# A change to a kernel

A Trainium2 kernel in raw Bass. Each change is traced through the code before it is run; then its result is given, and at the end why.

## The inputs

From the reference program:

~~~python
D_MODEL = 1024
BATCH = 1
SEQ = 2048
DEPTH = 1
CHUNK = 64
Q_BLOCK = 128
N_MIXERS = 3
D_FF = 4 * D_MODEL
EPS = 1e-6
A_HEADS = 8
A_HEAD_DIM = D_MODEL // (2 * A_HEADS)
A_V_DIM = 2 * A_HEAD_DIM
POOL_WINDOWS = (2, 4, 8, 16)
POOL_GROUP = D_MODEL // len(POOL_WINDOWS)
C_HEADS = 8
C_HEAD_DIM = D_MODEL // C_HEADS
C_KV_HEADS = 2
IDX_HEADS = 8
IDX_DIM = 64
TOPK_MAX = 256
C_SPLIT_SIZES = (C_HEADS * C_HEAD_DIM, C_KV_HEADS * C_HEAD_DIM, C_KV_HEADS * C_HEAD_DIM,
                 IDX_HEADS * IDX_DIM, IDX_DIM, IDX_HEADS)
C_IN = sum(C_SPLIT_SIZES)
kernel_name = "hybrid_diffattn_pool_dsa_trunk"
_drawn_inputs = setup_inputs
def setup_inputs(seed: int = 0) -> dict:
    key = jax.random.key(seed)
    ks = jax.random.split(key, 24)
    f32 = jnp.float32
    nA, nB, nC = _n_layers_of(0), _n_layers_of(1), _n_layers_of(2)
    def w(k, shape, fan_in, gain=1.0):
        return jax.random.normal(k, shape, f32) * (gain * fan_in ** -0.5)
    def g(k, shape):
        return 1.0 + 0.02 * jax.random.normal(k, shape, f32)
    def lam(k, shape):
        return 0.1 * jax.random.normal(k, shape, f32)
    return {
        "x": jax.random.normal(ks[0], (BATCH, SEQ, D_MODEL), f32),
        "norm1_g": g(ks[1], (DEPTH, D_MODEL)),
        "norm2_g": g(ks[2], (DEPTH, D_MODEL)),
        "a_w_in": w(ks[3], (nA, D_MODEL, 3 * D_MODEL), D_MODEL),
        "a_q_norm_g": g(ks[4], (nA, A_HEAD_DIM)),
        "a_k_norm_g": g(ks[5], (nA, A_HEAD_DIM)),
        "a_lambda_q1": lam(ks[6], (nA, A_HEAD_DIM)),
        "a_lambda_k1": lam(ks[7], (nA, A_HEAD_DIM)),
        "a_lambda_q2": lam(ks[8], (nA, A_HEAD_DIM)),
        "a_lambda_k2": lam(ks[9], (nA, A_HEAD_DIM)),
        "a_subln_g": g(ks[10], (nA, A_V_DIM)),
        "a_w_out": w(ks[11], (nA, A_HEADS * A_V_DIM, D_MODEL), A_HEADS * A_V_DIM, 0.5),
        "b_w_group": w(ks[12], (nB, len(POOL_WINDOWS), POOL_GROUP, POOL_GROUP), POOL_GROUP),
        "b_scale": g(ks[13], (nB, D_MODEL)),
        "c_w_in": w(ks[14], (nC, D_MODEL, C_IN), D_MODEL),
        "c_q_norm_g": g(ks[15], (nC, C_HEAD_DIM)),
        "c_k_norm_g": g(ks[16], (nC, C_HEAD_DIM)),
        "c_w_out": w(ks[17], (nC, C_HEADS * C_HEAD_DIM, D_MODEL), C_HEADS * C_HEAD_DIM, 0.5),
        "mlp_w1": w(ks[18], (DEPTH, D_MODEL, D_FF), D_MODEL),
        "mlp_w2": w(ks[19], (DEPTH, D_FF, D_MODEL), D_FF, 0.5),
    }
def setup_inputs(seed=0):
    import zlib
    import numpy as np
    out = dict(_drawn_inputs(seed))
    spreads = {}
    factors = {'norm1_g': 3.651,
     'norm2_g': 4.854,
     'a_q_norm_g': 7.743,
     'a_k_norm_g': 6.673,
     'a_lambda_q1': 5.427,
     'a_lambda_k2': 8.0,
     'a_subln_g': 6.43}
    for name, (base, spread) in spreads.items():
        noise = np.random.default_rng([zlib.crc32(name.encode()), seed]).standard_normal(out[name].shape)
        drawn = base * np.exp(spread * noise) if base else spread * noise
        out[name] = __import__('jax').numpy.asarray(drawn.astype(out[name].dtype))
    for name, factor in factors.items():
        out[name] = (out[name] * factor).astype(out[name].dtype)
    return out
~~~

## The kernel

This version passes the check below. Parts that the changes do not touch are left out, as marked.

~~~python
from contextlib import ExitStack
import concourse.bass as bass
from concourse import mybir
F32 = mybir.dt.float32
F32R = mybir.dt.float32r
BF16 = mybir.dt.bfloat16
ACT = mybir.ActivationFunctionType
ALU = mybir.AluOpType
AX = mybir.AxisListType
P = 128
S, D, DFF = 2048, 1024, 4096
H, DH = 8, 64
HD = 2 * DH
NT = S // P
KT = D // P
HALF = KT // 2
BANK = 512
TPB = BANK // P
# ... lines 19 to 30 left out
def late_banks(j):
    return bank_order(j)[len(early_banks(j)):]
# ... lines 33 to 44 left out
FIRST, MIDDLE, LAST, END = "first", "middle", "last", "end"
def turn_order(kind):
    order = []
    for j in range({END: 1}.get(kind, NT)):
        qk = [("qk", j - 1)] if kind in ((FIRST, MIDDLE) if j else (MIDDLE, LAST)) else []
        p = [("p", j - 1, n) for n in range(banks_of_tile(j - 1))] if kind != FIRST or j else []
        order += p[:1] + qk + p[1:] if j else qk + p
    return order
# ... lines 53 to 57 left out
def attention_steps(nc, x, norm1_g, w_in, q_g, k_g, lambdas, w_out, o_dram, u_t, w_out_raw, w_out_hi, w_out_lo):
    with ExitStack() as ctx:
# ... lines 60 to 71 left out
        k_hi = sb("k_hi", [P, 2, S], F32R)
        k_lo = sb("k_lo", [P, 2, S], F32R)
# ... lines 74 to 89 left out
        g_k = sb("g_k", [P, 1])
# ... lines 91 to 117 left out
        turn = ps("turn", [P, 2, BANK])
# ... lines 119 to 134 left out
        q_hi_set, k_hi_set, q_lo_set, k_lo_set = (
            sem("q_hi_set"), sem("k_hi_set"), sem("q_lo_set"), sem("k_lo_set"))
# ... lines 137 to 161 left out
        def act_split_weights(act, hp, pieces=range(4)):
            if positive(hp):
                act.wait_ge(proj_half, hp * 2 * NT)
            for n in pieces:
                act.wait_ge(w_loaded[n % 2], (hp * 2 + n // 2 + 1) * 48)
                act.activation(w_piece(w_hi, n), raw_piece(n), ACT.Copy).then_inc(w_hi_set, 1)
        def low_weights(engine, hp, n):
            engine.wait_ge(w_hi_set, hp * 4 + n + 1)
            engine.tensor_tensor(w_piece(w_lo, n), raw_piece(n), w_piece(w_hi, n).bitcast(F32), ALU.subtract)\
                .then_inc(w_lo_set[n % 2], 1)
        def act_split_u(act, hp, j, half):
# ... lines 173 to 176 left out
            act.activation(u_hi[:, kts, :], u_t[:, t, kts, :], ACT.Copy).then_inc(u_hi_set, 1)
        def pool_split_u(pool, hp, j, half):
# ... lines 179 to 181 left out
            pool.tensor_tensor(u_lo[:, kts, :], u_t[:, t, kts, :], u_hi[:, kts, :].bitcast(F32), ALU.subtract)\
                .then_inc(u_lo_set, 1)
        def pe_project(pe, hp, j, half):
            n = hp * NT + j
            if half == 0 and positive(n):
                pe.wait_ge(qkv_kept, n)
            if j == 0:
                for slot in range(2):
                    pe.wait_ge(w_lo_set[slot], hp * 2 + 1 + half)
            pe.wait_ge(u_lo_set, 2 * n + half + 1)
            for kt in range(half * HALF, (half + 1) * HALF):
                for a, w in ((u_hi, w_hi), (u_hi, w_lo), (u_lo, w_hi)):
                    last = pe.matmul(proj[:, 0:3 * HD], a[:, kt, :], w[:, kt, :],
                                     start=(kt == 0 and a is u_hi and w is w_hi),
                                     stop=(kt == KT - 1 and a is u_lo))
            last.then_inc(proj_half, 1)
        def act_keep_qkv(act, hp, j):
# ... lines 199 to 203 left out
            act.activation(qkv[:, j % 2, :], proj[:, 0:3 * HD], ACT.Copy).then_inc(qkv_kept, 1)
        def act_square_qk(act, hp, j):
            n = hp * NT + j
            act.wait_ge(qkv_kept, n + 1)
            if positive(n):
                act.wait_ge(qk_summed, n)
            act.activation(qk_sq[:, :], qkv[:, j % 2, 0:2 * HD], ACT.Square, scale=DH ** -0.5)\
               .then_inc(qk_squared, 1)
        def act_v(act, hp, j):
            t = NT - 1 - j % NT
            if not (isinstance(hp, int) and hp == 0):
                act.wait_ge(pv_done, (hp - 1) * GROUPS + group_index(j, banks_of_tile(j)))
            act.activation(v_s[:, t, 0:HD], qkv[:, j % 2, 2 * HD:3 * HD], ACT.Copy).then_inc(v_hi_set, 1)
        def low_v(engine, hp, j):
            t, n = NT - 1 - j % NT, hp * NT + j
            engine.wait_ge(v_hi_set, n + 1)
            engine.tensor_tensor(v_s[:, t, HD:2 * HD], qkv[:, j % 2, 2 * HD:3 * HD],
                                 v_s[:, t, 0:HD].bitcast(F32), ALU.subtract).then_inc(v_lo_set, 1)
        def dve_sum_qk(dve, hp, j):
            n = hp * NT + j
            dve.wait_ge(qk_squared, n + 1)
            if positive(n):
                dve.wait_ge(qk_var_set, n)
            dve.tensor_reduce(qk_ss[:, :], qk_sq[:, :].rearrange("p (g d) -> p g d", g=4), AX.X, ALU.add)\
               .then_inc(qk_summed, 1)
        def pool_project(pool, hp, j):
            n = hp * NT + j
            pool.wait_ge(qk_summed, n + 1)
            if positive(n):
                pool.wait_ge(qk_rs_set, n)
            pool.tensor_tensor(qk_var[:, :], qk_ss[:, :], eps[:, :], ALU.add).then_inc(qk_var_set, 1)
            pool.wait_ge(qk_var_set, n + 1)
            if positive(n):
                pool.wait_ge(qk_normed, n)
            pool.tensor_tensor(qk_rs[:, :], qk_var[:, :], minus_half[:, :], ALU.pow).then_inc(qk_rs_set, 1)
        def norm_qk(engine, hp, j):
            n = hp * NT + j
            engine.wait_ge(qk_rs_set, n + 1)
            if positive(n):
                engine.wait_ge(qk_turned, n)
            engine.tensor_tensor(
                qk_nat[:, :, :, :],
                qkv[:, j % 2, 0:2 * HD].rearrange("p (g d) -> p g d", g=4).unsqueeze(2)
                .to_broadcast([P, 4, 2, DH]),
                qk_rs[:, :].unsqueeze(2).unsqueeze(3).to_broadcast([P, 4, 2, DH]),
                ALU.mult).then_inc(qk_normed, 1)
        def pe_turn_qk(pe, hp, j, slot):
            n = hp * NT + j
            pe.wait_ge(qk_normed, n + 1)
            for g in range(4):
                last = pe.transpose(turn[:, slot, g * P:(g + 1) * P],
                                    qk_nat[:, g, :, :].rearrange("p a d -> p (a d)"), ident[:, :])
            last.then_inc(qk_turned, 1)
        def turned(slot, g, rows=slice(0, P)):
            return turn[rows, slot, g * 2 * P:(g + 1) * 2 * P].rearrange("p (m r) -> p m r", m=2)
        def act_turned_qk(act, hp, j, slot):
            t, n = NT - 1 - j % NT, hp * NT + j
            rows = slice(t * P, (t + 1) * P)
# ... lines 262 to 279 stand in the diff
                for j in range(2):
                    sp.dma_start(x_in[:, j, :], x[(NT - 1 - j) * P:(NT - j) * P, :]).then_inc(x_loaded[j], 16)
                sp.dma_start(g1_row, norm1_g.to_broadcast([P, D])).then_inc(g1_loaded, 16)
                load_weights(sp, 0, (0, 1))
                with nc.allow_non_contiguous_dma("gains and lambdas, once"):
                    for half in range(2):
                        sp.dma_start(g_q_raw[half * DH:(half + 1) * DH, :], q_g.rearrange("a d -> d a"))\
                          .then_inc(consts_loaded, 16)
                        sp.dma_start(g_k[half * DH:(half + 1) * DH, :], k_g.rearrange("a d -> d a"))\
                          .then_inc(consts_loaded, 16)
                    for n, v in enumerate(lambdas):
                        sp.dma_start(lam_v[:, n, :], v.to_broadcast([P, DH])).then_inc(consts_loaded, 16)
                load_weights(sp, 0, (2, 3))
                for j in range(2, NT):
                    sp.wait_ge(u_normed, j - 1)
                    sp.dma_start(x_in[:, j % 2, :], x[(NT - 1 - j) * P:(NT - j) * P, :])\
                      .then_inc(x_loaded[j % 2], 16)
            @block.gpsimd
            def _(pool):
                pool.memset(ident[:, :], 0.0).then_inc(ident_set, 1)
                pool.wait_ge(ident_set, 1)
                pool.affine_select(out=ident[:, :], in_=ident[:, :], compare_op=ALU.not_equal, fill=1.0,
                                   base=0, pattern=[[-1, P]], channel_multiplier=1).then_inc(ident_set, 1)
                pool.memset(minus_half[:, :], -0.5).then_inc(ident_set, 1)
                pool.memset(eps[:, :], EPS).then_inc(ident_set, 1)
                def x_factor(j):
                    pool.wait_ge(x_squared, j + 1)
                    pool.tensor_tensor(x_var[:, j % 2:j % 2 + 1], x_ss[:, j % 2:j % 2 + 1], eps[:, 0:1], ALU.add)\
                        .then_inc(x_var_set, 1)
                    pool.wait_ge(x_var_set, j + 1)
                    if j >= 2:
                        pool.wait_ge(u_normed, j - 1)
                    pool.tensor_tensor(x_rs[:, j % 2:j % 2 + 1], x_var[:, j % 2:j % 2 + 1],
                                       minus_half[:, 0:1], ALU.pow).then_inc(x_rs_set, 1)
                pool.wait_ge(ident_set, 4)
                x_factor(0)
                x_factor(1)
                low_weights(pool, 0, 0)
                for half in range(2):
                    pool_split_u(pool, 0, 0, half)
                low_weights(pool, 0, 2)
                for j in range(NT):
                    if j + 2 < NT:
                        x_factor(j + 2)
                    if j + 1 < NT:
                        for half in range(2):
                            pool_split_u(pool, 0, j + 1, half)
                    pool_project(pool, 0, j)
            @block.scalar
            def _(act):
                def x_square(j):
                    act.wait_ge(x_loaded[j % 2], 16 * (j // 2 + 1))
                    if j >= 1:
                        act.wait_ge(x_squared, j)
                    if j >= 2:
                        act.wait_ge(x_var_set, j - 1)
                    act.activation(x_junk, x_in[:, j % 2, :], ACT.Square, scale=D ** -0.5,
# ... lines 337 to 361 left out
            def _(dve):
                def u_norm(j):
                    dve.wait_ge(x_rs_set, j + 1)
                    if j >= 2:
                        dve.wait_ge(u_turned, j - 1)
                    dve.scalar_tensor_tensor(u_nat[:, j % 2, :], x_in[:, j % 2, :], x_rs[:, j % 2:j % 2 + 1],
                                             g1_row, ALU.mult, ALU.mult).then_inc(u_normed, 1)
                def u_keep(j):
                    dve.wait_ge(u_turned, j + 1)
                    dve.tensor_copy(u_t[:, NT - 1 - j, :, :].rearrange("p a b -> p (a b)"),
                                    scores[:, 2 * (j % 2):2 * (j % 2) + 2, :].rearrange("p a b -> p (a b)"))\
                       .then_inc(u_kept, 1)
                for par in range(2):
                    dve.memset(o_sum[:, par, :], 0.0).then_inc(o_stored[par], 16)
                dve.wait_ge(g1_loaded, 16)
                u_norm(0)
                u_norm(1)
                u_keep(0)
                low_weights(dve, 0, 1)
                dve.memset(mask_l[:, :], 0.0).then_inc(consts_set, 1)
                dve.memset(mask_r[:, :], 0.0).then_inc(consts_set, 1)
                dve.wait_ge(consts_set, 2)
                dve.memset(mask_l[0:1, 0:DH], 1.0).then_inc(consts_set, 1)
                dve.memset(mask_r[0:1, :], MASKED).then_inc(consts_set, 1)
                dve.wait_ge(consts_loaded, 16 * 8)
                dve.tensor_tensor(lam_w[:, :, :], lam_v[:, 0::2, :], lam_v[:, 1::2, :], ALU.mult)\
                   .then_inc(consts_set, 1)
                dve.tensor_scalar(g_q[:, :], g_q_raw[:, :], SCALE, None, ALU.mult).then_inc(consts_set, 1)
                dve.wait_ge(consts_set, 6)
                dve.tensor_reduce(lam_s[:, :], lam_w[:, :, :], AX.X, ALU.add).then_inc(lam_step, 1)
                dve.wait_ge(lam_step, 2)
                dve.tensor_tensor(lam_d[:, :], lam_e[:, 1:2], lam_e[:, 0:1], ALU.subtract).then_inc(lam_step, 1)
                dve.wait_ge(lam_step, 3)
                dve.tensor_scalar(neg_lam[:, :], lam_d[:, :], LAMBDA_INIT, None, ALU.subtract)\
                   .then_inc(lam_step, 1)
                low_weights(dve, 0, 3)
                for j in range(NT):
                    if j + 1 < NT:
                        u_keep(j + 1)
                    if j:
                        norm_qk(dve, 0, j - 1)
                    if j + 2 < NT:
                        u_norm(j + 2)
                    if j:
                        dve_turned_qk(dve, 0, j - 1, (j - 1) % 2)
                    dve_sum_qk(dve, 0, j)
                    low_v(dve, 0, j)
                norm_qk(dve, 0, NT - 1)
                dve_turned_qk(dve, 0, NT - 1, (NT - 1) % 2)
            @block.tensor
            def _(pe):
                def turn_u(j):
                    pe.wait_ge(u_normed, j + 1)
                    if j >= 2:
                        pe.wait_ge(u_kept, j - 1)
                    for kt in range(KT):
                        last = pe.transpose(scores[:, 2 * (j % 2) + kt // TPB, (kt % TPB) * P:(kt % TPB + 1) * P],
                                            u_nat[:, j % 2, kt * P:(kt + 1) * P], ident[:, :])
# ... lines 420 to 426 stand in the diff
                for j in range(NT):
                    if j + 1 < NT:
                        turn_u(j + 1)
                    for half in range(2):
                        pe_project(pe, 0, j, half)
                    if j:
                        turn_qk(j - 1)
                turn_qk(NT - 1)
        fills = {kind: turn_order(kind) for kind in (FIRST, MIDDLE, LAST, END)}
        assert all(len(fills[kind]) % 2 == 0 for kind in (FIRST, MIDDLE)) and NT % 2 == 0
        fills[END] = ([None] if len(fills[LAST]) % 2 else []) + fills[END]
        def slot_of(kind, what):
            return fills[kind].index(what) % 2
        def wait_slot(pe, h, kind, what):
            at, order = fills[kind].index(what), fills[kind]
            if at < 2 and kind == FIRST:
                return
            if at < 2:
                order = [(w[0], w[1] - NT) + w[2:] for w in fills[LAST if kind == END else MIDDLE][-2:]]
                if kind == END and None in fills[END]:
                    at -= 1
                last = order[at]
            else:
                last = order[at - 2]
# ... lines 451 to 457 stand in the diff
                n = bank_order(j).index(bank)
                if m == 1:
                    pe.wait_ge(exp_done, h * SCORED + score_index(j, 0, n) + 1)
                elif j:
                    before = bank_order(j - 1).index(bank)
# ... lines 463 to 468 stand in the diff
                masked = bank == banks_of(j) - 1
                if masked:
                    pe.matmul(scores[:, bank, width - DH:width], mask_l[:, :], mask_r[:, :],
                              start=True, stop=False, skip_group_check=True)
                pe.matmul(scores[:, bank, 0:width], q, k_hi[:, m, keys], start=not masked, stop=False,
                          skip_group_check=True)
                last = pe.matmul(scores[:, bank, 0:width], q, k_lo[:, m, keys], start=False, stop=True,
                                 skip_group_check=True)
                last.then_inc(scored, 1)
        def dve_max(dve, h, j, m, banks):
            par = j % 2
            for bank in banks:
                n = bank_order(j).index(bank)
                dve.wait_ge(scored, h * SCORED + score_index(j, m, n) + 1)
                dve.tensor_reduce(mx[:, par, m, n:n + 1], scores[:, bank, 0:bank_width(j, bank)], AX.X, ALU.max)\
                   .then_inc(bank_max, 1)
        def dve_bias(dve, h, j, m):
            par, nb = j % 2, banks_of(j)
            dve.wait_ge(bank_max, h * SCORED + score_index(j, m, nb))
            dve.tensor_reduce(bias[:, par, m:m + 1], mx[:, par, m, 0:nb], AX.X, ALU.max, negate=True)\
               .then_inc(bias_set, 1)
        def act_exps(act, h, j, m, banks):
            par = j % 2
            if banks[0] == banks_of(j) - 1:
                act.wait_ge(bias_set, h * 2 * NT + 2 * j + m + 1)
                if m == 0 and positive(h * GROUPS + group_index(j - 1, 0)):
                    act.wait_ge(p_turned, h * GROUPS + group_index(j - 1, 0))
                if m == 1 and positive(h * GROUPS + groups_before(j)):
                    act.wait_ge(combined, h * GROUPS + groups_before(j))
            for bank in banks:
                n, width = bank_order(j).index(bank), bank_width(j, bank)
                dst = (p_all[:, par, :] if m == 0 else p1)[:, bank * BANK:bank * BANK + width]
                act.activation(dst, scores[:, bank, 0:width], ACT.Exp, bias=bias[:, par, m:m + 1],
                               accum_out=z_part[:, par, m, n:n + 1]).then_inc(exp_done, 1)
        def group_columns(j, n):
            bank = bank_order(j % NT)[n]
            return slice(bank * BANK, bank * BANK + bank_width(j % NT, bank))
        def dve_coefficient(dve, h, j):
            par, nb = j % 2, banks_of_tile(j)
            dve.wait_ge(exp_done, h * SCORED + 2 * group_index(j, nb))
            dve.tensor_reduce(z[:, par, :], z_part[:, par, :, 0:nb], AX.X, ALU.add).then_inc(z_summed, 1)
            dve.wait_ge(z_summed, h * NT + j + 1)
            dve.reciprocal(rz[:, par, :], z[:, par, :]).then_inc(z_inverted, 1)
            dve.wait_ge(z_inverted, h * NT + j + 1)
            dve.tensor_scalar(neg_c[:, par:par + 1], z[:, par, 0:1], rz[:, par, 1:2], neg_lam[:, :],
                              ALU.mult, ALU.mult).then_inc(c_set, 1)
        def dve_combine(dve, h, j):
            par = j % 2
            dve.wait_ge(c_set, h * NT + j + 1)
            for bank in bank_order(j % NT):
                cols = slice(bank * BANK, bank * BANK + bank_width(j % NT, bank))
                dve.scalar_tensor_tensor(p_all[:, par, cols], p1[:, cols], neg_c[:, par:par + 1],
                                         p_all[:, par, cols], ALU.mult, ALU.add).then_inc(combined, 1)
        def pe_turn_p(pe, h, kind, j, n):
            bank = bank_order(j % NT)[n]
            pe.wait_ge(combined, h * GROUPS + group_index(j, n) + 1)
            wait_slot(pe, h, kind, ("p", j, n))
            slot = slot_of(kind, ("p", j, n))
            for c in range(bank_width(j % NT, bank) // P):
                at = bank * BANK + c * P
                last = pe.transpose(turn[:, slot, c * P:(c + 1) * P], p_all[:, j % 2, at:at + P], ident[:, :])
            last.then_inc(p_turned, 1)
        def act_turned_p(act, h, kind, j, n):
# ... lines 532 to 536 left out
            act.activation(pt_hi[:, g % 2, 0:width], turn[:, slot_of(kind, ("p", j, n)), 0:width], ACT.Copy)\
               .then_inc(pt_hi_set, 1)
        def dve_turned_p(dve, h, kind, j, n):
# ... lines 540 to 542 left out
            dve.tensor_tensor(pt_lo[:, g % 2, 0:width], turn[:, slot_of(kind, ("p", j, n)), 0:width],
                              pt_hi[:, g % 2, 0:width].bitcast(F32), ALU.subtract).then_inc(pt_lo_set, 1)
        def pe_values(pe, h, j, n):
# ... lines 546 to 552 left out
            for c in range(tiles):
# ... lines 554 to 556 left out
                last = pe.matmul(o_acc[:, 0:HD], pt_lo[:, g % 2, c * P:(c + 1) * P], v[:, 0:HD], start=False,
                                 stop=(n == nb - 1 and c == tiles - 1), skip_group_check=True)
            last.then_inc(pv_done, 1)
        def act_output_low(act, h, j):
            par, a = j % 2, h * NT + j
            act.wait_ge(pv_done, h * GROUPS + group_index(j, banks_of_tile(j)))
            act.wait_ge(z_inverted, a + 1)
            act.activation(o_tmp[:, par, :], o_acc[:, HD:2 * HD], ACT.Copy, scale=rz[:, par, 0:1])\
               .then_inc(o_low_set, 1)
        def dve_output(dve, h, j):
            par, a = j % 2, h * NT + j
            dve.wait_ge(o_low_set, a + 1)
            dve.wait_ge(o_stored[par], 16 * (h * (NT // 2) + j // 2 + 1))
            dve.scalar_tensor_tensor(o_sum[:, par, :], o_acc[:, 0:HD], rz[:, par, 0:1], o_tmp[:, par, :],
                                     ALU.mult, ALU.add).then_inc(o_summed, 1)
        def act_square_output(act, h, j):
            par, a = j % 2, h * NT + j
            act.wait_ge(o_summed, a + 1)
            act.activation(o_tmp[:, par, :], o_sum[:, par, :], ACT.Square, scale=HD ** -0.5,
                           accum_out=o_ss[:, par:par + 1])\
               .then_inc(o_squared, 1)
        def pool_output(pool, h, j):
            par, a = j % 2, h * NT + j
            pool.wait_ge(o_squared, a + 1)
            pool.tensor_tensor(o_var[:, par:par + 1], o_ss[:, par:par + 1], eps[:, 0:1], ALU.add)\
                .then_inc(o_var_set, 1)
            pool.wait_ge(o_var_set, a + 1)
            pool.tensor_tensor(o_rs[:, par:par + 1], o_var[:, par:par + 1], minus_half[:, 0:1], ALU.pow)\
                .then_inc(o_rs_set, 1)
        def act_norm_output(act, h, j):
            par, a = j % 2, h * NT + j
            act.wait_ge(o_rs_set, a + 1)
            act.activation(o_sum[:, par, :], o_sum[:, par, :], ACT.Copy, scale=o_rs[:, par:par + 1])\
               .then_inc(o_normed, 1)
        def store_outputs(sp, h, tiles):
            cols = bass.ds(h * HD if isinstance(h, int) else sp.snap(h * HD), HD)
            for j in tiles:
                t = NT - 1 - j
                sp.wait_ge(o_normed, h * NT + j + 1)
                sp.dma_start(o_dram[t * P:(t + 1) * P, cols], o_sum[:, j % 2, :])\
                  .then_inc(o_stored[j % 2], 16)
        def run_heads(engine, head):
            head(0, FIRST)
            with engine.Fori(1, H - 1) as h:
                head(h, MIDDLE)
            head(H - 1, LAST)
            head(H, END)
        def steps(kind):
            for j in range(2 if kind == END else NT):
                scoring, projecting = kind != END, kind in (FIRST, MIDDLE)
                yield (j, scoring, projecting,
                       projecting if j else kind in (MIDDLE, LAST),
                       kind != FIRST if j == 0 else kind != END,
                       kind != FIRST or j >= 2)
        def pe_head(pe, h, kind):
            for j, scoring, projecting, projected, one_back, two_back in steps(kind):
                order = bank_order(j)
                def turn_qk():
                    wait_slot(pe, h, kind, ("qk", j - 1))
                    pe_turn_qk(pe, h + 1, j - 1, slot_of(kind, ("qk", j - 1)))
                if scoring:
                    pe_scores(pe, h, j, 0, late_banks(j) if j else order[:-1])
                if two_back:
# ... lines 620 to 629 stand in the diff
                    pe_scores(pe, h, j, 1, order)
                if projected and j:
                    turn_qk()
                if projecting:
                    pe_project(pe, h + 1, j, 1)
                if one_back:
                    for n in range(1, banks_of_tile(j - 1)):
                        pe_turn_p(pe, h, kind, j - 1, n)
                        if scoring and n >= 2:
                            pe_scores(pe, h, j + 1, 0, early_banks(j + 1)[n - 2:n - 1])
                        pe_values(pe, h, j - 1, n - 1)
        def act_head(act, h, kind):
            for j, scoring, projecting, projected, one_back, two_back in steps(kind):
                nb = banks_of_tile(j - 1)
                order = bank_order(j)
                if projecting and j == 0:
                    act_split_weights(act, h + 1, (0, 1))
                if two_back:
                    act_output_low(act, h, j - 2)
                if projecting and j == 0:
                    for half in range(2):
                        act_split_u(act, h + 1, 0, half)
                if projected and j == 0:
                    act_turned_qk(act, h + 1, j - 1, slot_of(kind, ("qk", j - 1)))
                if projecting and j == 0:
                    act_split_weights(act, h + 1, (2,))
                if scoring:
                    act_exps(act, h, j, 0, order)
                if projecting and j == 0:
                    act_split_weights(act, h + 1, (3,))
                if one_back:
                    act_turned_p(act, h, kind, j - 1, 0)
                if two_back:
                    act_square_output(act, h, j - 2)
                if two_back and (kind in (FIRST, MIDDLE) or (kind == LAST and j < 2)):
                    act_v(act, h + 1, j - 2)
                if projecting and j < NT - 1:
                    act_split_u(act, h + 1, j + 1, 0)
                if projected and j:
                    act_turned_qk(act, h + 1, j - 1, slot_of(kind, ("qk", j - 1)))
                if two_back:
                    act_norm_output(act, h, j - 2)
                if scoring:
                    act_exps(act, h, j, 1, order[:2])
                if projecting and j and nb <= 2:
                    act_keep_qkv(act, h + 1, j)
                    act_square_qk(act, h + 1, j)
                if one_back and nb > 1:
                    act_turned_p(act, h, kind, j - 1, 1)
                if scoring and order[2:]:
                    act_exps(act, h, j, 1, order[2:])
                if one_back and nb > 2:
                    act_turned_p(act, h, kind, j - 1, 2)
                if projecting and (j == 0 or nb > 2):
                    act_keep_qkv(act, h + 1, j)
                    act_square_qk(act, h + 1, j)
                if projecting and j < NT - 1:
                    act_split_u(act, h + 1, j + 1, 1)
                if one_back and nb > 3:
                    act_turned_p(act, h, kind, j - 1, 3)
                if kind == LAST and j >= NT - KT:
                    act.wait_ge(w_out_loaded, 16 * KT)
                    act.activation(w_out_hi[:, j - (NT - KT), :], w_out_raw[:, j - (NT - KT), :],
                                   ACT.Copy).then_inc(w_out_hi_set, 1)
        def dve_head(dve, h, kind):
            for j, scoring, projecting, projected, one_back, two_back in steps(kind):
                nb = banks_of_tile(j - 1)
# ... lines 697 to 710 stand in the diff
                    if nb > 3:
                        dve_coefficient(dve, h, j - 1)
                    dve_combine(dve, h, j - 1)
                if two_back:
                    dve_output(dve, h, j - 2)
                if projected and j == 0:
                    dve_turned_qk(dve, h + 1, j - 1, slot_of(kind, ("qk", j - 1)))
                if scoring and j == 0:
                    dve_max(dve, h, j, 0, order[-1:])
                    dve_bias(dve, h, j, 0)
                if one_back and j == 0:
                    dve_combine(dve, h, j - 1)
                if projecting and j == 0:
                    low_weights(dve, h + 1, 3)
                if projected and j and not pool_norms(j - 1):
                    norm_qk(dve, h + 1, j - 1)
                if one_back and nb <= 2:
                    dve_turned_p(dve, h, kind, j - 1, 0)
                if scoring:
                    dve_max(dve, h, j, 1, order)
                    dve_bias(dve, h, j, 1)
                if one_back and nb > 2:
                    dve_turned_p(dve, h, kind, j - 1, 0)
                if projected and j:
                    dve_turned_qk(dve, h + 1, j - 1, slot_of(kind, ("qk", j - 1)))
                if projecting and j and nb <= 2:
                    dve_sum_qk(dve, h + 1, j)
                for n in range(1, min(nb, 3)):
                    if one_back:
                        dve_turned_p(dve, h, kind, j - 1, n)
                    if scoring:
                        dve_max(dve, h, j + 1, 0, early_banks(j + 1)[n - 1:n])
                if projecting and nb > 2:
                    dve_sum_qk(dve, h + 1, j)
                if one_back and nb > 3:
                    dve_turned_p(dve, h, kind, j - 1, 3)
        def pool_head(pool, h, kind):
            for j, scoring, projecting, projected, one_back, two_back in steps(kind):
                if projecting and j == 0:
                    low_weights(pool, h + 1, 0)
                    for half in range(2):
                        pool_split_u(pool, h + 1, 0, half)
                    low_weights(pool, h + 1, 2)
                if two_back:
                    pool_output(pool, h, j - 2)
                if two_back and (kind in (FIRST, MIDDLE) or (kind == LAST and j < 2)):
                    low_v(pool, h + 1, j - 2)
                if projecting and j < NT - 1:
                    pool_split_u(pool, h + 1, j + 1, 0)
                if projecting and j == 0:
                    pool_split_u(pool, h + 1, 1, 1)
                if projecting:
                    pool_project(pool, h + 1, j)
                    if pool_norms(j):
                        norm_qk(pool, h + 1, j)
                    if 0 < j < NT - 1:
                        pool_split_u(pool, h + 1, j + 1, 1)
                if kind == LAST and j >= NT - KT:
                    kt = j - (NT - KT)
                    pool.wait_ge(w_out_hi_set, kt + 1)
                    pool.tensor_tensor(w_out_lo[:, kt, :], w_out_raw[:, kt, :],
                                       w_out_hi[:, kt, :].bitcast(F32), ALU.subtract).then_inc(w_out_lo_set, 1)
# ... lines 773 to 807 left out
def output_step(nc, x, o_dram, sub_g, norm2_g, h_dram, u2_dram, w_hi, w_lo, u4,
                w1, w1_raw, w1_loaded):
    with ExitStack() as ctx:
# ... lines 811 to 831 left out
        o_turn = ctx.enter_context(nc.psum_tensor("o_turn", [P, D], F32))
        u_turn = ctx.enter_context(nc.psum_tensor("u_turn", [P, D], F32))
        product = ctx.enter_context(nc.psum_tensor("product", [P, 2, D], F32))
# ... lines 835 to 845 left out
        LAST = NT // 2 - 1
# ... lines 847 to 865 left out
        with nc.Block() as block:
            @block.sync
            def _(sp):
                def rows(r, q):
# ... lines 870 to 884 left out
                def tile(r, q):
                    ats = {"this": rows(r, q), "next": rows(r + 1, q)}
# ... lines 887 to 894 left out
                load(0, 0, rows(0, 0))
                load(0, 1, rows(0, 1))
# ... lines 897 to 923 left out
            def _(act):
                def split_o(r, q):
# ... lines 926 to 929 left out
                    act.activation(ot_hi[:, q, :], o_turn[:, :], ACT.Copy, scale=g_o[:, :]).then_inc(ot_hi_set, 1)
                def split_u(r, q):
# ... lines 932 to 934 left out
                    act.activation(split_target(u_hi, 0, r, q), u_turn[:, :], ACT.Copy).then_inc(u_hi_set, 1)
                def tile(r, q):
# ... lines 937 to 945 left out
                    act.activation(u_nat[:, q, :], h_out[:, q, :], ACT.Square, scale=D ** -0.5,
# ... lines 947 to 949 left out
                act.activation(g_o[:, :], g_raw[:, :], ACT.Copy, scale=1.0 - LAMBDA_INIT).then_inc(g_set, 1)
# ... lines 951 to 955 left out
            def _(dve):
                def split_o(r, q):
                    n = r * 2 + q
                    dve.wait_ge(ot_hi_set, n + 1)
                    dve.scalar_tensor_tensor(ot_lo[:, q, :], o_turn[:, :], g_o[:, :], ot_hi[:, q, :].bitcast(F32),
                                             ALU.mult, ALU.subtract).then_inc(ot_lo_set, 1)
                def norm_u(r, q):
                    n = r * 2 + q
                    dve.wait_ge(h_rs_set, n + 1)
                    dve.scalar_tensor_tensor(u_nat[:, q, :], h_out[:, q, :], h_rs[:, q:q + 1], g2_row[:, :],
                                             ALU.mult, ALU.mult).then_inc(u_normed, 1)
                def split_u(r, q):
                    dve.wait_ge(u_hi_set, r * 2 + q + 1)
                    dve.tensor_tensor(split_target(u_lo, 1, r, q), u_turn[:, :],
                                      split_target(u_hi, 0, r, q).bitcast(F32), ALU.subtract)\
# ... lines 971 to 992 left out
            def _(pe):
                def turn_o(r, q):
# ... lines 995 to 997 left out
                    for kt in range(KT):
                        last = pe.transpose(o_turn[:, kt * P:(kt + 1) * P], o_in[:, q, kt * P:(kt + 1) * P],
                                            ident[:, :])
                    last.then_inc(o_turned, 1)
                def turn_u(r, q):
# ... lines 1003 to 1005 left out
                    for kt in range(KT):
                        last = pe.transpose(u_turn[:, kt * P:(kt + 1) * P], u_nat[:, q, kt * P:(kt + 1) * P],
                                            ident[:, :])
                    last.then_inc(u_turned, 1)
                def half(r, q, dh):
# ... lines 1011 to 1015 left out
                    for kt in range(KT):
                        for a, w in ((ot_hi, w_hi), (ot_hi, w_lo), (ot_lo, w_hi)):
                            last = pe.matmul(product[:, q, cols], a[:, q, kt * P:(kt + 1) * P], w[:, kt, cols],
                                             start=(kt == 0 and a is ot_hi and w is w_hi),
                                             stop=(kt == KT - 1 and a is ot_lo))
                    last.then_inc(multiplied, 1)
# ... lines 1022 to 1032 left out
def mlp_step(nc, h_dram, u2_dram, w1, w2, out, y, hid_hi, hid_lo, u4, w1_raw, w1_loaded):
    with ExitStack() as ctx:
# ... lines 1035 to 1052 left out
        banks = ctx.enter_context(nc.psum_tensor("banks", [P, 8, BANK], F32))
# ... lines 1054 to 1072 left out
        with nc.Block() as block:
# ... lines 1074 to 1094 left out
            def _(pool):
                def split_w1(it, n):
                    pool.wait_ge(w1_hi_set, it * W1N + n + 1)
                    pool.tensor_tensor(w1_lo[:, n % 2, :, :], w1_raw[:, n % 2, :, :],
                                       w1_hi[:, n % 2, :, :].bitcast(F32), ALU.subtract).then_inc(w1_lo_set, 1)
                def body(b, it, chunk):
                    split_w1(it, 0)
                    split_w1(it, 1)
                    for j in range(FT):
                        for n in range(NH):
                            pool.wait_ge(hid_hi_set, it * E + j * NH + n + 1)
                            rows = slice(n * BANK, (n + 1) * BANK)
                            pool.tensor_tensor(hid_lo[:, j, rows], relu_sq[:, n, :],
                                               hid_hi[:, j, rows].bitcast(F32), ALU.subtract)\
# ... lines 1109 to 1113 left out
            def _(act):
# ... lines 1115 to 1126 left out
                def split_w1(it, n):
# ... lines 1128 to 1132 left out
                    act.activation(w1_hi[:, n % 2, :, :], w1_raw[:, n % 2, :, :], ACT.Copy).then_inc(w1_hi_set, 1)
                def body(b, it, chunk):
# ... lines 1135 to 1144 left out
                    for j in range(FT):
                        for n in range(NH):
# ... lines 1147 to 1151 left out
                            act.activation(hid_hi[:, j, n * BANK:(n + 1) * BANK], relu_sq[:, n, :], ACT.Copy)\
# ... lines 1153 to 1156 left out
                        act.activation(w2_hi[:, j // 2, (j % 2) * 2:(j % 2) * 2 + 2, :], w2_raw[:, j % 2, :, :],
                                       ACT.Copy).then_inc(w2_hi_set, 1)
# ... lines 1159 to 1162 left out
            def _(dve):
                def body(b, it, chunk):
                    for j in range(FT):
                        for n in range(NH):
# ... lines 1167 to 1172 left out
                            dve.scalar_tensor_tensor(relu_sq[:, n, :], banks[:, j * NH + n, :], 0.0, relu[:, n, :],
                                                     ALU.max, ALU.mult).then_inc(sq_set, 1)
                        dve.wait_ge(w2_hi_set, it * W2N + j + 1)
                        piece = (slice(None), j // 2, slice((j % 2) * 2, (j % 2) * 2 + 2))
                        dve.tensor_tensor(w2_lo[piece], w2_raw[:, j % 2, :, :], w2_hi[piece].bitcast(F32),
                                          ALU.subtract).then_inc(w2_lo_set, 1)
# ... lines 1179 to 1189 left out
            def _(pe):
                def body(b, it, chunk):
                    for j in range(FT):
                        pe.wait_ge(w1_lo_set, it * W1N + j + 1)
                        for n in range(NH):
# ... lines 1195 to 1199 left out
                            for kt in range(KT):
                                for w, u in ((w1_hi, u_hi), (w1_hi, u_lo), (w1_lo, u_hi)):
                                    last = pe.matmul(banks[:, e, :], w[:, j % 2, kt, :],
# ... lines 1203 to 1205 left out
                            last.then_inc(hid_done, 1)
                    for g in range(G):
# ... lines 1208 to 1216 left out
                        for j in range(FT):
                            for a, w in ((hid_hi, w2_hi), (hid_hi, w2_lo), (hid_lo, w2_hi)):
                                last = pe.matmul(banks[:, g % 8, :], a[:, j, t * P:(t + 1) * P], w[:, dh, j, :],
                                                 start=(j == 0 and a is hid_hi and w is w2_hi),
                                                 stop=(j == FT - 1 and a is hid_lo))
                        last.then_inc(y_done, 1)
# ... lines 1223 to 1264 left out
~~~

## The check

Each version is built for the chip and then run in the instruction-level simulator with its race detector on. The run must end, and the outputs must be finite and agree with the reference within bounds. A version can fail by a data race, a semaphore race, a deadlock, NaN or inf, wrong values, a read of memory that it has not written, or a refusal by the build. The simulator fills memory that was never written with NaN and refuses most reads of bytes that still belong to an earlier tile.

## Change 1, to the kernel above

~~~diff
--- before.py
+++ after.py
@@ -262,18 +262,19 @@
             act.wait_ge(qk_turned, n + 1)
             if not (isinstance(hp, int) and hp == 0):
                 act.wait_ge(scored, (hp - 1) * SCORED + 2 * group_index(j, banks_of_tile(j)))
+            act.activation(k_hi[:, :, rows], turned(slot, 1), ACT.Copy, scale=g_k[:, :]).then_inc(k_hi_set, 1)
             act.activation(q_s[:, :, rows], turned(slot, 0), ACT.Copy, scale=g_q[:, :]).then_inc(q_hi_set, 1)
-            act.activation(k_hi[:, :, rows], turned(slot, 1), ACT.Copy, scale=g_k[:, :]).then_inc(k_hi_set, 1)
         def dve_turned_qk(dve, hp, j, slot):
             t, n = NT - 1 - j % NT, hp * NT + j
             rows, low = slice(t * P, (t + 1) * P), slice(DH, P)
             dve.wait_ge(k_hi_set, n + 1)
+            dve.scalar_tensor_tensor(k_lo[:, :, rows], turned(slot, 1), g_k[:, :],
+                                     k_hi[:, :, rows].bitcast(F32), ALU.mult, ALU.subtract)\
+               .then_inc(k_lo_set, 1)
+            dve.wait_ge(q_hi_set, n + 1)
             dve.scalar_tensor_tensor(q_s[low, :, rows], turned(slot, 0, low), g_q[low, :],
                                      q_s[low, :, rows].bitcast(F32), ALU.mult, ALU.subtract)\
                .then_inc(q_lo_set, 1)
-            dve.scalar_tensor_tensor(k_lo[:, :, rows], turned(slot, 1), g_k[:, :],
-                                     k_hi[:, :, rows].bitcast(F32), ALU.mult, ALU.subtract)\
-               .then_inc(k_lo_set, 1)
         with nc.Block() as block:
             @block.sync
             def _(sp):
@@ -420,7 +421,7 @@
                     last.then_inc(u_turned, 1)
                 def turn_qk(j):
                     if j >= 2:
-                        pe.wait_ge(k_lo_set, j - 1)
+                        pe.wait_ge(q_lo_set, j - 1)
                     pe_turn_qk(pe, 0, j, j % 2)
                 pe.wait_ge(ident_set, 4)
                 turn_u(0)
@@ -451,7 +452,7 @@
             if last[0] == "p":
                 pe.wait_ge(pt_lo_set, h * GROUPS + group_index(last[1], last[2]) + 1)
             else:
-                pe.wait_ge(k_lo_set, (h + 1) * NT + last[1] + 1)
+                pe.wait_ge(q_lo_set, (h + 1) * NT + last[1] + 1)
         def pe_scores(pe, h, j, m, banks):
             t = NT - 1 - j
             for bank in banks:
@@ -463,6 +464,8 @@
                     pe.wait_ge(exp_done, h * SCORED + score_index(j - 1, 1, before) + 1)
                 else:
                     pe.wait_ge(k_lo_set, h * NT + NT - TPB * bank)
+                    if n == 0:
+                        pe.wait_ge(q_lo_set, h * NT + 1)
                 width = bank_width(j, bank)
                 q = q_s[:, m, t * P:(t + 1) * P]
                 keys = slice(bank * BANK, bank * BANK + width)
@@ -620,10 +623,10 @@
                     pe_values(pe, h, j - 2, banks_of_tile(j - 2) - 1)
                 if projected and j == 0:
                     turn_qk()
+                if projecting:
+                    pe_project(pe, h + 1, j, 0)
                 if scoring and j == 0:
                     pe_scores(pe, h, j, 0, order[-1:])
-                if projecting:
-                    pe_project(pe, h + 1, j, 0)
                 if one_back:
                     pe_turn_p(pe, h, kind, j - 1, 0)
                 if scoring:
@@ -697,14 +700,17 @@
                 order = bank_order(j)
                 if one_back and nb <= 3:
                     dve_coefficient(dve, h, j - 1)
-                if scoring:
-                    dve_max(dve, h, j, 0, late_banks(j) if j else order[:-1])
-                    if j:
-                        dve_bias(dve, h, j, 0)
+                if scoring and j:
+                    dve_max(dve, h, j, 0, late_banks(j))
+                    dve_bias(dve, h, j, 0)
+                if scoring and j == 0:
+                    dve_max(dve, h, j, 0, order[:2])
                 if j == 1 and projecting:
                     dve_sum_qk(dve, h + 1, 0)
                 if projected and j == 0:
                     norm_qk(dve, h + 1, j - 1)
+                if scoring and j == 0:
+                    dve_max(dve, h, j, 0, order[2:-1])
                 if projecting and j == 0:
                     low_weights(dve, h + 1, 1)
                 if one_back and j:
~~~

### Trace

1. The hunks, in order.
- `act_turned_qk`: the `k_hi` copy (increments `k_hi_set`) now precedes the `q_s` copy (`q_hi_set`). Both read the PSUM slot `turn[:, slot]`.
- `dve_turned_qk`: the `k_lo` op comes first, behind `k_hi_set`. A new `wait_ge(q_hi_set, n + 1)` follows, then the low half of `q_s` (`q_lo_set`).
- Prologue `turn_qk` and `wait_slot`: the slot-free wait moves from `k_lo_set` to `q_lo_set`.
- `pe_scores`: for j == 0, m == 0, n == 0 a new wait `q_lo_set >= h*NT + 1`.
- `pe_head`: `pe_project(h+1, j, 0)` moves ahead of the last bank of scores at j == 0.
- `dve_head`: at j == 0 `dve_max` is split into `order[:2]` and `order[2:-1]`, with `norm_qk` between them.

2. Geometry of `turn`. The shape is `[P, 2, BANK]` with BANK = 512 columns. The dtype sits in the left-out `ps` helper. The printed code transposes `p_all` into `turn` and subtracts `pt_hi.bitcast(F32)` from it, which treats it as fp32. One slot is then 512 × 4 B = 2 KiB per partition, one bank's size. `turned(slot, 0)` covers columns 0:256 (1 KiB) and `turned(slot, 1)` covers columns 256:512. Both halves lie in the slot that `pe_turn_qk` fills with four transposes, g = 0..3.

3. The old order on that bank. ScalarE read q and then k, and incremented `k_hi_set` on the second op. VectorE began with `wait_ge(k_hi_set, n + 1)`, so both of its reads were gated on the last ScalarE instruction touching the slot.

4. The new order, trip hp = 0, j = 0: n = 0, t = 15, slot 0.
- ScalarE op A reads `turn[:, 0, 256:512]` on partitions 0 to 127 and raises `k_hi_set` to 1.
- ScalarE op B, next in its queue with no wait, reads `turn[:, 0, 0:256]` on partitions 0 to 127 and raises `q_hi_set` to 1.
- VectorE passes `wait_ge(k_hi_set, 1)` once A completes. Op C then reads `turned(slot, 1)` = `turn[:, 0, 256:512]` on all 128 partitions.
Does anything order B against C? C waits only on A. B waits on nothing from VectorE. The new `wait_ge(q_hi_set, n + 1)` stands after C and guards only the `q_s` op.

5. Is a read beside a read harmless? The Trainium skill, "PSUM — Partial Sum Buffer", states that two different engines on one bank and 32-partition quadrant at once raise a collision. It includes a ScalarE read against a VectorE read, and disjoint columns of the bank; different quadrants are safe. B and C both span all four quadrants of the same slot. Their columns differ, which that rule does not excuse.

6. Overlap in time. B follows A directly on ScalarE. C is released by A's completion. If VectorE is already standing at the wait, the two streams of 256 columns run together. If VectorE arrives late they miss each other, but no semaphore chain joins them on any schedule. Before C at prologue j = 1, VectorE runs `u_keep(2)`, `norm_qk(0, 0)` and `u_norm(3)`, which wait on `u_turned`, `qk_rs_set`, `x_rs_set`. The left-out ScalarE prologue (lines 337 to 361) fixes where `x_square(3)` stands against `act_turned_qk`, so a chance chain there cannot be judged.

7. The head loop is printed in full for ScalarE. Take h = 0, j = 1: `act_turned_qk(1, 0)` has n = 16. After B come `act_exps(j, 1, order[:2])`. VectorE before `dve_turned_qk(1, 0)` runs `dve_max(j, 1)`, `dve_bias(j, 1)` and `dve_turned_p(j-1, 0)`. These depend on `scored` for (1, m=1) and on `pt_hi_set`. The scores wait on `exp_done` of m = 0, and `act_turned_p(j-1, 0)` sets `pt_hi_set`; both ScalarE steps come before `act_turned_qk`. Nothing ScalarE does after B reaches C. The pair is unordered on this trip and repeats per tile up to n = 127, the j = 0 step of LAST.

8. The in-place `q_s` op reads `q_s[low]`, written by B, and now waits `q_hi_set >= n + 1`, which B itself increments. That read-after-write is closed, and so is its PSUM read against both ScalarE reads, since VectorE has waited for A and B by then.

9. Slot reuse by TensorE. Prologue j = 2 waits `q_lo_set >= 1`. That increment comes from the last VectorE op on slot 0, which follows waits on A and B. C is covered only by standing earlier on the same engine queue, and it is a read of the slot; the old code had the mirror arrangement with the two ops swapped. `wait_slot` uses the value `(h+1)*NT + last[1] + 1`, and `q_lo_set` counts one per tile like `k_lo_set`, so at h = 0, last = ("qk", 0) the value 17 is reachable.

10. Queries in `pe_scores`. At j = 0 the tile is t = 15, written at n = h*16, so `q_lo_set >= h*16 + 1` is the right count. Keys of bank b wait `k_lo_set >= h*16 + 16 - 4b`; bank 0 needs all 16 tiles. The query tile t = 0 (count h*16 + 16) is read at j = 15. That wait on `k_lo_set` no longer implies its low half. For h ≥ 1 a later `wait_slot` on `q_lo_set` or on `pt_lo_set`, set by later VectorE ops, carries it. At h = 0 the boundary of the prologue block lies between; how it synchronises is not printed.

11. Moved `pe_project(h+1, 0, 0)`. It needs `qkv_kept >= (h+1)*16`, `w_lo_set[0]`, `w_lo_set[1] >= hp*2 + 1`, and `u_lo_set`. VectorE's `low_weights(h+1, 1)` follows `dve_max(order[2:-1])`, whose scores TensorE issues first. ScalarE's pieces (0, 1) and `act_split_u` come before `act_turned_qk` and wait on `proj_half` of the previous head. Piece 3 is needed only by half 1, which still follows the last score bank. No cycle forms.

12. Split `dve_max` at j = 0. With four banks, `order[:2]`, `order[2:-1]` and the later `order[-1:]` cover indices 0, 1, 2, 3 once each and in sequence, so `bank_max` counts are unchanged. `norm_qk(h+1, -1)` waits on `qk_rs_set` and `qk_turned`, both from the earlier step, and TensorE's first three banks do not depend on it. `bank_order` itself is left out.

13. Weighing. No deadlock, count error or illegal operand turned up. The fault found is the ScalarE read B against the VectorE read C on the same bank of `turn`, with no semaphore between them, introduced by the swap and repeated on every tile. The open question is whether the race detector flags a read against a read at disjoint columns; the listed failure includes PSUM bank conflicts and the hardware rule names this pairing. The expected result is a data race in the form of a bank conflict on `turn`, probably at the first `dve_turned_qk` of the prologue.

Verdict before the run: it fails with a data race (chance of passing: 24 in 100).

### Result

The version failed with a data race.

~~~text
PsumBankConflict: PSUM bank conflict (core 0): DVE READ(turn) and the earlier Activation READ(turn) both use PSUM bank 4, partitions 0-31, and nothing orders them: the earlier instruction is Activation instruction #19 and engine DVE is only synchronized with Activation instructions through #18.
Prior Instruction I-405 : ACT Activation out=[dt.float32r@q_s_set+1920:[[4096, 128], [2048, 2], [1, 128]]] in=[dt.float32@turn_set:[[1024, 128], [1, 256]], 0, dt.float32@g_q_set:[[1, 128], [1, 1]], 0] func=ActivationFunctionType.Copy  update:S[q_hi_set]++1
Current Instruction I-730 : DVE TensorScalarPtr wait:S[k_hi_set]>=1 out=[dt.float32r@k_lo_set+1920:[[4096, 128], [2048, 2], [1, 128]]] in=[dt.float32@turn_set+256:[[1024, 128], [1, 256]], dt.float32@g_k_set:[[1, 128], [1, 1]], dt.float32@k_hi_set+1920:[[4096, 128], [2048, 2], [1, 128]]] op0=AluOpType.mult reverse0=False op1=AluOpType.subtract reverse1=False apply_transpose=False is_tensor_scalar_addr=False is_scalar_tensor_tensor=True is_tensor_tensor_scan=False negate_second_output=False  update:S[k_lo_set]++1
~~~

## Trying a fix

Step 4 found it: its B is Activation #19 (I-405), its C the DVE read I-730, both on `turn` bank 4, with DVE synchronized only through #18, its A. The `q_hi_set` wait must precede `k_lo`; this keeps the key-first order.

~~~diff
--- before.py
+++ after.py
@@ -269,8 +269,8 @@
             rows, low = slice(t * P, (t + 1) * P), slice(DH, P)
             dve.wait_ge(k_hi_set, n + 1)
+            dve.wait_ge(q_hi_set, n + 1)
             dve.scalar_tensor_tensor(k_lo[:, :, rows], turned(slot, 1), g_k[:, :],
                                      k_hi[:, :, rows].bitcast(F32), ALU.mult, ALU.subtract)\
                .then_inc(k_lo_set, 1)
-            dve.wait_ge(q_hi_set, n + 1)
             dve.scalar_tensor_tensor(q_s[low, :, rows], turned(slot, 0, low), g_q[low, :],
                                      q_s[low, :, rows].bitcast(F32), ALU.mult, ALU.subtract)\
~~~

Both VectorE reads of a slot now follow both ScalarE reads, on every tile. The `q_s` copy has no wait of its own behind the `k_hi` copy, so the earlier wait adds no cycle, and the count n + 1 is unchanged. The remaining risk is a second fault: the query tile t = 0 no longer covered by `k_lo_set`, though later `combined` waits order it before its use, or the moved projection at j = 0. Chance of passing: 88 in 100.

The patched version passed the check.

The run confirms that the earlier `q_hi_set` wait removes the conflict and that no second fault stood behind it in the check; the patched version was not run on a chip. The patch cures the fault. It gives up the overlap of the `k_lo` op with the `q_s` copy and keeps the key-first order. The kept `k_hi_set` wait is implied by the new one. The moved `pe_project` and the split `dve_max` passed here but were not tested alone.

## Why change 1 failed

The rule comes from the Trainium skill, "PSUM — Partial Sum Buffer": two engines may not touch one bank and quadrant at once, reads and disjoint columns included. In the original kernel `k_hi_set` was incremented by the last ScalarE read of the slot, so the one wait at the head of `dve_turned_qk` protected both VectorE reads. By the same page, a run on a chip in which the two streams overlap would meet a collision error and mostly wrong read data (not run on a chip).

The trace in hindsight. The forecast was right, and by the right cause. Steps 4 and 5 decided it. One clause is false: step 13 says the listed failure includes PSUM bank conflicts, while the printed check lists a data race and names no bank conflict; the forecast did not hang on it. Step 2 inferred fp32 for `turn` from the printed code that uses it, the `ps` helper being left out; the message shows `dt.float32` with a row of 1024. Step 6 left open a chance chain through the unprinted ScalarE prologue; the message shows none at n = 0. Step 13's doubt is settled: the detector flags reads at disjoint columns. Steps 10 and 12 rested in part on unprinted lines. Steps 11 and 12 expected no fault from the moved `pe_project` and the split `dve_max`, and the patched version passed with both in place.

To carry over. When the order of one engine's accesses to a PSUM bank is changed, check that every access by another engine to the same bank and quadrant is still ordered, directly or through a chain of waits, against each of them, not only against the one whose output it consumes.
